# A change to a kernel

A Trainium2 kernel in Tile. Each change is traced through the code before it is run; then its result is given, and at the end why.

## The inputs

From the reference program:

~~~python
D_MODEL = 1024
BATCH = 1
SEQ = 1024
DEPTH = 2
N_MIXERS = 2
N_ATTN_LAYERS = (DEPTH + 1) // 2
N_POOL_LAYERS = DEPTH // 2
N_HEADS = 8
HEAD_DIM = D_MODEL // (2 * N_HEADS)
V_DIM = 2 * HEAD_DIM
QK_WIDTH = 2 * N_HEADS * HEAD_DIM
ROT_DIM = HEAD_DIM // 4
ROPE_THETA = 500000.0
Q_BLOCK = 128
SUBLN_EPS = 1e-5
POOL_WINDOWS = (2, 4, 8, 16)
N_POOL_GROUPS = len(POOL_WINDOWS)
POOL_GROUP_DIM = D_MODEL // N_POOL_GROUPS
N_GROUPS = 4
EXPERTS_PER_GROUP = 8
N_EXPERTS = N_GROUPS * EXPERTS_PER_GROUP
TOP_K = 2
D_EXPERT = D_MODEL // 2
MOE_BLOCK = 128
ROUTER_BIAS_SCALE = 0.01
DEEPNORM_ALPHA = (2 * DEPTH) ** 0.25
DEEPNORM_BETA = (8 * DEPTH) ** -0.25
LN_EPS = 1e-5
CHUNK = 64
EPS = 1e-6
ROPE_THETA_2 = 10000.0
RET_HEADS = 4
RET_HEAD_DIM = 64
RET_WIDTH = RET_HEADS * RET_HEAD_DIM
MLA_HEADS = 8
MLA_NOPE = 64
MLA_ROPE = 32
MLA_V = 64
MLA_WIDTH = MLA_HEADS * MLA_V
MLA_Q_RANK = 256
MLA_KV_RANK = 128
GLA_HEADS = 4
GLA_DK = 32
GLA_DV = 64
GLA_KWIDTH = GLA_HEADS * GLA_DK
def setup_inputs(seed=0):
    out = dict(first_inputs(seed))
    for name, value in second_inputs(seed + 1).items():
        if name != "x":
            out[name + "_2"] = value
    return out
def setup_inputs(seed=0):
    import zlib
    import numpy as np
    out = dict(_drawn_inputs(seed))
    spreads = {}
    factors = {'attn_lk1': 3.566,
     'attn_lq2': 4.2,
     'attn_sub_g': 4.379,
     'pool_scale': 6.112,
     'moe_b_grp_router': 6.973,
     'moe_b_exp_router': 5.045,
     'norm_w_2': 6.9,
     'ada_b_2': 2.87,
     'mla_q_norm_2': 8.0,
     'w_uq_2': 2.723,
     'mla_kv_norm_2': 8.0,
     'gla_b_g2_2': 8.0,
     'gla_norm_2': 8.0,
     'final_norm_2': 2.874}
    for name, (base, spread) in spreads.items():
        noise = np.random.default_rng([zlib.crc32(name.encode()), seed]).standard_normal(out[name].shape)
        drawn = base * np.exp(spread * noise) if base else spread * noise
        out[name] = jnp.asarray(drawn.astype(out[name].dtype))
    for name, factor in factors.items():
        out[name] = (out[name] * factor).astype(out[name].dtype)
    return out
~~~

## The kernel

This version passes the check below. Parts that the changes do not touch are left out, as marked.

~~~python
import math
from contextlib import ExitStack
import numpy as np
import concourse.bass as bass
import concourse.tile as tile
from concourse import mybir
from concourse.bass import ds
F32 = mybir.dt.float32
F32R = mybir.dt.float32r
BF16 = mybir.dt.bfloat16
I32 = mybir.dt.int32
AF = mybir.ActivationFunctionType
ALU = mybir.AluOpType
AX = mybir.AxisListType
PSUM = bass.MemoryType.PSUM
S = 1024
D = 1024
P = 128
NT = S // P
KD = D // P
NH = 8
# ... lines 22 to 53 left out
    same = ch[:, None] == ch[None, :]
# ... lines 55 to 57 left out
class Ctx:
# ... lines 59 to 61 left out
    def name(self, s):
        self.n += 1
        return f"{s}_{self.n}"
    def split(self, src, hi, lo, hi_eng="act"):
        nc = self.nc
        if hi_eng == "act":
            nc.scalar.activation(hi, src, AF.Copy)
        elif hi_eng == "dve":
            nc.vector.tensor_copy(hi, src)
        else:
            nc.gpsimd.tensor_copy(hi, src)
        (nc.gpsimd if hi_eng == "pool" else nc.vector).tensor_tensor(lo, src, hi.bitcast(F32), op=ALU.subtract)
# ... lines 74 to 78 left out
    def transpose_split(self, src, hi, lo, ps, scale=None):
        nc = self.nc
        for g in range(2):
            tp = ps.tile([P, 4, P], F32, tag="tp", name=self.name("tp"))
# ... lines 83 to 85 left out
    def load_raw(self, view, pool, tag):
        raw = pool.tile([P, 2048], F32, tag=tag, name=self.name("wraw"))
        a, b = view.shape[1:]
        raw = raw.rearrange("p (a b) -> p a b", b=b)
        self.nc.sync.dma_start(raw, view)
        return raw
    def split_w(self, raw, pool, tag, lo_eng=None):
        a, b = raw.shape[1:]
        w = pool.tile([P, 2, a, b], F32R, tag=tag, name=self.name("wcut"))
        hi, lo = w[:, 0], w[:, 1]
        self.nc.scalar.activation(hi, raw, AF.Copy)
        (lo_eng or self.nc.vector).tensor_tensor(lo, raw, hi.bitcast(F32), op=ALU.subtract)
# ... lines 98 to 102 left out
class Weights:
    def __init__(self, g, slots, cut):
        self.g, self.cut = g, cut
        self.use(slots)
    def use(self, slots, turn=0):
        self.slots, self.turn = slots, turn
    def load(self, view):
        raw = self.g.load_raw(view, *self.slots[self.turn % len(self.slots)])
        self.turn += 1
        return raw
    def split(self, raw, lo_eng=None):
        return self.g.split_w(raw, *self.cut, lo_eng)
def phase_qkv(g, x_in, v_sb, fill):
# ... lines 116 to 118 left out
    with tc.tile_pool(name="p1", bufs=1) as p1, tc.tile_pool(name="p1w", bufs=2) as pw, \
         tc.tile_pool(name="p1ps", bufs=2, space=PSUM) as ps:
# ... lines 121 to 131 left out
        for b in range(4):
            for wi, dst in ((0, qd), (1, kd)):
                c0 = wi * D + b * 256
                raw, first = piece(c0) if first is None else first, None
# ... lines 136 to 175 left out
            raw = piece(c0)
# ... lines 177 to 184 left out
class Attention:
# ... lines 186 to 212 left out
    def spare(self):
# ... lines 214 to 216 left out
    def load(self, h):
        g, nc, a = self.g, self.g.nc, self.g.a
        qk = self.qk[h] = []
        for m in range(2):
            r = 2 * h + m
            q, kh, kl = (self.pk[h % 2].tile([P, S], F32R, tag=f"{n}{m}", name=g.name(n)) for n in ("q", "kh", "kl"))
            nc.sync.dma_start(q.bitcast(F32), a["qd"][r].rearrange("s d t -> (s d) t"))
            for half in range(2):
                nc.sync.dma_start(kh[64 * half:64 * half + 64].bitcast(F32), a["kd"][r, 0])
                nc.sync.dma_start(kl[64 * half:64 * half + 64].bitcast(F32), a["kd"][r, 1])
            qk.append((q, kh, kl))
    def tile(self):
        return self.PS.tile([P, S], F32, tag="S", name=self.g.name("S"))
    def scores(self, h, i):
        g, nc, B = self.g, self.g.nc, self.g.nc.vector
# ... lines 232 to 263 left out
        B.scalar_tensor_tensor(f, sm[0], self.nlam, f, op0=ALU.mult, op1=ALU.mult)
# ... lines 265 to 314 left out
    def turn_out(self, h):
        nc, o = self.g.nc, self.oraw.pop(h)
        tp = self.tile()
# ... lines 318 to 320 left out
    def run(self, oT, fill):
        g, tc = self.g, self.g.tc
        self.oT = oT
        with tc.tile_pool(name="p2k", bufs=1) as pk, tc.tile_pool(name="p2c", bufs=1) as pc, tc.tile_pool(name="p2p", bufs=2) as self.pp, \
             tc.tile_pool(name="p2ps", bufs=4, space=PSUM) as self.PS:
            self.pk.append(pk)
            self.lambdas(pc)
            self.last = pc.tile([P, NT], F32, name="osq_last")
            st = {}
            order = (("long", 0, 0), ("long", 1, 1), ("short", 2, 2), ("short", 0, 0), ("long", 2, 1), ("short", 1, 1))
            for n in range(4 * NH + 2):
                for kind, step, lag in order:
                    u = n - lag
                    if not 0 <= u < 4 * NH:
                        continue
                    h, k = divmod(u, 4)
                    i = k if kind == "short" else 7 - k
                    if step == 0:
                        if kind == "long" and k == 0:
                            if h + 1 < NH:
                                self.load(h + 1)
                            self.oraw[h] = self.pp.tile([P, NT, P], F32, tag="oraw", name=g.name("oraw"))
                            self.s0[h] = self.pp.tile([P, NT], F32, tag="s0", name=g.name("s0"), bufs=3)
                            fill(h)
                        st[kind, u] = self.scores(h, i)
                    elif step == 1:
                        st[kind, u] = self.turn(st[kind, u], i)
                    else:
                        self.out(st.pop((kind, u)), h, i)
                        if kind == "short" and k == 3:
                            self.norm(h)
                if n % 4 == 3 and n >= 7:
                    self.turn_out(n // 4 - 1)
            self.turn_out(NH - 1)
ALPHA = 4.0 ** 0.25
def layer_norm(g, pool, z, dst, gb, eps=1e-5):
# ... lines 357 to 369 left out
def spread_norm(g, pool, z, gb, eps=1e-5):
# ... lines 371 to 384 left out
def load_gb(g, pool, tag, layer, n):
    gb = pool.tile([P, 2, D], F32, tag=tag, name=g.name("gb"))
    for j, a in enumerate((g.a["ln_g"], g.a["ln_b"])):
        g.nc.sync.dma_start(gb[:, j], a[layer, n:n + 1].broadcast_to([P, D]))
    return gb
class Moe:
    def __init__(self, g, layer, wp, pool, h, hd, yd):
        self.g, self.l, self.wp, self.rt, self.h, self.hd, self.yd = g, layer, wp, pool, h, hd, yd
# ... lines 393 to 400 left out
        wg, wu, wd = (a[n][layer] for n in ("moe_w_gate", "moe_w_up", "moe_w_down"))
        rows = lambda w, kb: w[kb * 512:kb * 512 + 512].rearrange("(k p) c -> p k c", p=P)
        cols = lambda w, n: w[:, n * 512:n * 512 + 512].rearrange("(k p) c -> p k c", p=P)
        self.views, self.raws = [], []
# ... lines 405 to 410 left out
        for _ in range(n):
# ... lines 412 to 416 left out
    def turn(self, t, ps, pool):
# ... lines 418 to 420 left out
        for q in range(2):
            tp = ps.tile([P, 4, P], F32, tag="tp", name=g.name("tp"))
# ... lines 423 to 429 left out
        lp = ps.tile([P, 512], F32, tag="tp", name=g.name("lp"))
# ... lines 431 to 436 left out
    def temp(self, pool, lead, T, trail, n, dt=F32):
        lead, trail = tuple(lead), tuple(trail)
# ... lines 439 to 441 left out
        return x[:, 0:math.prod(shape)].rearrange(f"p ({' '.join(names)}) -> p {' '.join(names)}", **dict(zip(names, shape)))
# ... lines 443 to 453 left out
    def route(self, t0, t1, pool, ps):
        g, nc = self.g, self.g.nc
        T, B = t1 - t0, nc.vector
        ts = slice(t0, t1)
        lg = self.lg[:, ts]
        if t0 == 0:
# ... lines 460 to 463 left out
            self.idx = pool.tile([P, 2, 32], I32, name=g.name("idx"))
            self.sg = pool.tile([P, 32], F32, name=g.name("sg"))
            self.sums(ps, "tb", bufs=2)
# ... lines 467 to 490 left out
        if t1 == NT:
            self.slots()
# ... lines 493 to 496 left out
        B.tensor_reduce(gp, gx, axis=AX.X, op=ALU.add)
# ... lines 498 to 502 left out
        B.tensor_scalar(dp, dl, 1.0, None, op0=ALU.add)
# ... lines 504 to 507 left out
        if t1 == NT:
# ... lines 509 to 518 left out
            self.nround = pool.tile([P, 1], I32, name=g.name("nround"))
            B.tensor_copy(self.nround, rn)
    def sums(self, ps, tag, **kw):
        self.tb, self.tg = (ps.tile([P, n, 32], F32, tag=tag, name=self.g.name("tb"), **kw) for n in (2, 1))
    def windows(self, pool, t0, t1):
        g, B, T, ts = self.g, self.g.nc.vector, t1 - t0, slice(t0, t1)
# ... lines 525 to 532 left out
        self.sum(self.tb, A, Bm[:, :, :, 0:2], t0, t1)
# ... lines 534 to 543 left out
    def slots(self):
        self.g.nc.vector.tensor_scalar(self.idx, self.tb, 2.0 * S, None, op0=ALU.add)
    def slot_gates(self):
        self.g.nc.vector.tensor_copy(self.sg, self.tg[:, 0])
    def gather(self, xg, idx):
        self.g.nc.gpsimd.indirect_dma_start(out=xg, out_offset=None, in_=self.hd,
            in_offset=bass.IndirectOffsetOnAxis(ap=idx, axis=0), bounds_check=S - 1, oob_is_err=False)
    def x_t(self, xg, pool, ps):
        g = self.g
        xh = pool.tile([P, KD, P], F32R, tag="xgh", name=g.name("xgh"))
        xl = pool.tile([P, KD, P], F32R, tag="xgl", name=g.name("xgl"))
        g.transpose_split(xg.rearrange("p (k d) -> p k d", d=P), xh, xl, ps)
        return xh, xl
    def gate_up(self, wg, wu, x, pool, ps, lo_eng=None):
        g, nc = self.g, self.g.nc
        acc = [ps.tile([P, 512], F32, tag=f"acc{j}", name=g.name("gu")) for j in range(2)]
        for kb in range(2):
            for j, w in enumerate((wg, wu)):
                if w is None:
                    wh, wl = self.next_w(lo_eng)
                else:
                    wh, wl = self.wp.split(self.wp.load(w[kb * 512:kb * 512 + 512].rearrange("(k p) c -> p k c", p=P)))
                for k in range(4):
                    kk = 4 * kb + k
                    g.mm3(acc[j], x[0][:, kk], x[1][:, kk], wh[:, k], wl[:, k], kk == 0, kk == KD - 1)
# ... lines 569 to 572 left out
    def down(self, wd, sg, gate, yidx, pool, ps, no_dep):
# ... lines 574 to 576 left out
        tp = ps.tile([P, 4, P], F32, tag="tp", name=g.name("tp"))
        sv = sg.rearrange("p (k d) -> p k d", d=P)
        for k in range(4):
            nc.tensor.transpose(tp[:, k], sv[:, k], g.ident)
        g.split(tp, hh, hl)
        y = pool.tile([P, D], F32, tag="yo", name=g.name("yo"))
        for n in range(2):
            if wd is None:
                wh, wl = self.next_w()
            else:
                wh, wl = self.wp.split(self.wp.load(wd[:, n * 512:n * 512 + 512].rearrange("(k p) c -> p k c", p=P)))
# ... lines 588 to 590 left out
            if n == 0:
                nc.scalar.activation(y[:, 0:512], acc, AF.Copy, scale=gate)
            else:
                nc.vector.tensor_scalar(y[:, 512:1024], acc, gate, None, op0=ALU.mult)
        st = nc.gpsimd.indirect_dma_start(out=self.yd, out_offset=bass.IndirectOffsetOnAxis(ap=yidx, axis=0), in_=y, in_offset=None,
                                          bounds_check=2 * S - 1, oob_is_err=False)
        if no_dep is not None:
# ... lines 598 to 604 stand in the diff
        with tc.tile_pool(name=g.name("moex"), bufs=1, **near) as xp, tc.tile_pool(name=g.name("moe"), bufs=2, **near) as pool, \
             tc.tile_pool(name=g.name("moeps"), bufs=2, space=PSUM, **near) as ps:
            xgs = [xp.tile([P, D], F32, name=g.name("xg")) for _ in range(2)]
            for x in xgs:
                nc.gpsimd.memset(x, 0.0)
            no_dep = []
            self.gather(xgs[0], self.idx[:, 0, 0:1])
            self.gather(xgs[1], self.idx[:, 0, 1:2])
            pend = None
# ... lines 614 to 621 stand in the diff
                    x = self.x_t(xgs[(e + 1) % len(xgs)], pool, ps)
                if pend is not None:
                    pe, psg = pend
# ... lines 625 to 630 stand in the diff
                self.sums(ps, "tp")
                for t0 in (0, 4):
                    self.gates(self.windows(self.rt, t0, t0 + 4), t0, t0 + 4)
                self.slots()
                self.slot_gates()
                with tc.For_i(0, 32, 1) as e:
                    ic = pool.tile([P, 2, 1], I32, tag="ic", name=g.name("ic"))
                    nc.vector.tensor_copy(ic, self.idx[:, :, ds(e, 1)])
                    gc = pool.tile([P, 1], F32, tag="gc", name=g.name("gc"))
                    nc.vector.tensor_copy(gc, self.sg[:, ds(e, 1)])
                    self.gather(xgs[0], ic[:, 0])
                    x = self.x_t(xgs[0], pool, ps)
                    one = lambda w: w[ds(e, 1)].rearrange("o r c -> (o r) c")
                    sg = self.gate_up(one(wg), one(wu), x, pool, ps)
                    self.down(one(wd), sg, gc, ic[:, 1], pool, ps, None)
    def combine(self, t, y, pool, gb):
        g, nc, z = self.g, self.g.nc, self.h[t]
        nc.sync.dma_start(y, self.yd.rearrange("(k t p) d -> t p k d", k=2, p=P)[t])
        nc.gpsimd.tensor_tensor(y[:, 0], y[:, 0], y[:, 1], op=ALU.add)
        nc.vector.scalar_tensor_tensor(z, z, ALPHA, y[:, 0], op0=ALU.mult, op1=ALU.add)
        spread_norm(g, pool, z, gb)
        return z
def consts(g, pool, tmp):
# ... lines 654 to 658 left out
    tri = tmp.tile([P, P], F32, name="tri_f")
# ... lines 660 to 667 left out
    nc.vector.tensor_scalar(g.rounds, g.iota[:, 0:8], 128.0, 128.0, op0=ALU.mult, op1=ALU.add)
    g.tcode = pool.tile([P, 2, NT, 2], F32, name="tcode")
    nc.sync.dma_start(g.tcode, a["tcode"])
    g.mhalf = pool.tile([P, 8], F32, name="mhalf")
    nc.vector.memset(g.mhalf, -0.5)
    g.mone = pool.tile([P, 8], F32, name="mone")
    nc.vector.memset(g.mone, -1.0)
# ... lines 675 to 681 stand in the diff
    with tc.tile_pool(name=g.name("pl"), **near) as pool, tc.tile_pool(name=g.name("plps"), space=PSUM, **near) as ps:
        def cut(t):
            ah, al = (pool.tile([P, KD, P], F32R, tag=tag, name=g.name(tag)) for tag in ("ah", "al"))
            n = KD // len(act)
            for ks in firsts if t == 0 else (order,):
                for j in range(len(act)):
                    k = [x for x in ks if x // n == j]
                    if k:
                        k0, k1 = min(k), max(k) + 1
                        g.split(act[j][:, k0 - j * n:k1 - j * n, t * P:t * P + P], ah[:, k0:k1], al[:, k0:k1])
            return ah, al
        def mm(acc, a, n, ks):
            for k in ks:
                wh, wl = W[2 * n + k // 4]
                g.mm3(acc, a[0][:, k], a[1][:, k], wh[:, k % 4], wl[:, k % 4], k == order[0], k == order[-1])
        a = cut(0)
        for t in range(NT):
            z = h[t]
            acc = [ps.tile([P, 512], F32, tag=f"acc{n}", name=g.name("acc"), bufs=1) for n in range(2)]
            nxt = cut(t + 1) if t + 1 < NT else None
            if t == NT - 2:
                released()
            if t == 0:
                for ks in firsts:
                    for n in range(2):
                        mm(acc[n], a, n, ks)
            for n in range(2):
                if t > 0:
                    mm(acc[n], a, n, order)
                    if n == 0:
                        hT = moe.turn(t - 1, ps, pool)
                    else:
                        moe.logits(t - 1, hT, ps)
                zn = z[:, n * 512:n * 512 + 512]
# ... lines 716 to 721 stand in the diff
        g.mm3(acc, wh[:, k, col:col + P], wl[:, k, col:col + P], xh[:, k], xl[:, k], k == 0, k == nk - 1)
class Pooling:
# ... lines 724 to 737 stand in the diff
        g = self.g
        acc = ps.tile([P, 512], F32, tag="acc", name=g.name("acc"))
        t_gemm(g, *w, m * P, *x[half], acc)
        g.nc.scalar.activation(self.chunk(gi, m)[:, half * 512:half * 512 + 512], acc, AF.Copy)
    def features(self, gi, m, pool):
        g, nc = self.g, self.g.nc
        w, u = 2 << gi, self.chunk(gi, m)
# ... lines 745 to 751 left out
        nc.vector.tensor_mul(first[:, :w], cur[:, :w], self.mavg[:, gi, :w])
# ... lines 753 to 755 left out
    def group(self, gi, ps):
        g, nc = self.g, self.g.nc
        ph, pl = (self.R.tile([P, 2, S], F32R, tag=tag, name=g.name("ph")) for tag in ("r6", "r7"))
        for m in range(2):
            g.split(self.chunk(gi, m), ph[:, m], pl[:, m])
        gh, gl = (x[:, 2 * gi:2 * gi + 2] for x in self.wg)
        for m in range(2):
            for half in range(2):
                acc = ps.tile([P, 512], F32, tag="acc", name=g.name("acc"))
                sl = slice(half * 512, half * 512 + 512)
                t_gemm(g, gh, gl, m * P, ph[:, :, sl], pl[:, :, sl], acc, 2)
# ... lines 767 to 772 stand in the diff
        nc.sync.dma_start(self.ls, a["pool_scale"].rearrange("o (k p) -> p (o k)", p=P))
        self.y = [self.H.tile([P, 4, S], F32, tag="wcut", name=g.name("yT")) for _ in range(2)]
        for half in range(2):
            for j in range(2):
                for m in range(2):
# ... lines 778 to 793 stand in the diff
        for j in (2, 3):
            self.group(self.order[j], ps)
def mod_rows(g, layer, blk, pool, buf, state):
    nc, a = g.nc, g.a
    if "c" not in state:
        c = pool.tile([P, KD], F32, tag="c", name="c_raw", bufs=1)
        nc.sync.dma_start(c, a["c_2"].rearrange("o (k p) -> p (o k)", p=P))
        ce = pool.tile([P, KD], F32, tag="ce", name="c_exp", bufs=1)
# ... lines 802 to 821 left out
def mod_store(g, md, pool, ps, state):
# ... lines 823 to 825 left out
    layer, sl, s = state.pop("sum")
    acc = ps.tile([P, 512], F32, tag="tp", name=g.name("mod"))
    nc.tensor.matmul(acc[0:1], state["one"], s, start=True, stop=True)
    b = pool.tile([1, 512], F32, tag="adab", name=g.name("adab"), bufs=1)
    nc.sync.dma_start(b, g.a["ada_b_2"][layer:layer + 1, sl])
    nc.vector.tensor_add(b, acc[0:1], b)
# ... lines 832 to 856 stand in the diff
        B.tensor_scalar(cs[:, 0], cs[:, 0], -2.0, 1.0, op0=ALU.mult, op1=ALU.add)
        B.tensor_scalar(cs[:, 1], cs[:, 1], cst[:, 2 + j:3 + j], None, op0=ALU.mult)
        nc.sync.dma_start(rd[j, :, :, sl].rearrange("a p t -> p a t"), cs)
class Second:
    def __init__(self, g, H, R, md, zd, mixd, rd, qrd, xnext):
        self.g, self.H, self.R = g, H, R
        self.md, self.zd, self.mixd, self.rd, self.qrd, self.xnext = md, zd, mixd, rd, qrd, xnext
    def pool(self, name, bufs, **kw):
        return self.g.tc.tile_pool(name=self.g.name(name), bufs=bufs, reuse_waits="tile", **kw)
    def h(self, shape, dtype=F32):
# ... lines 867 to 881 stand in the diff
        nc.scalar.activation(junk, x, AF.Square, accum_out=ss)
        nc.vector.tensor_scalar(ss, ss, 1.0 / D, 1e-6, op0=ALU.mult, op1=ALU.add)
        return g.rsqrt(pool, ss, [P, 1])
    def take_input(self, t, x, pool, hn=None):
        g, nc = self.g, self.g.nc
        hn = pool.tile([P, D], F32, tag="hn", name=g.name("hn")) if hn is None else hn
        rs = self.rms(x, hn, pool)
        nc.vector.scalar_tensor_tensor(hn, x, rs, self.mod[:, 0], op0=ALU.mult, op1=ALU.mult)
        nc.gpsimd.tensor_tensor(hn, hn, self.mod[:, 1], op=ALU.add)
        return hn
    def turn_input(self, t, hn, tp=None):
        g, nc = self.g, self.g.nc
        if tp is None:
            tp = self.PS.tile([P, S], F32, tag="tp", name=g.name("tp"))
        tp = tp.rearrange("p (k t) -> p k t", t=P)
        for k in range(KD):
            nc.tensor.transpose(tp[:, k], hn[:, k * P:k * P + P], g.ident)
        g.split(tp, *(x[:, :, t % 4 * P:t % 4 * P + P] for x in self.x2[t // 4]))
    def piece(self, c0):
        g, nc = self.g, self.g.nc
        raw = self.W.tile([P, KD, P], F32, tag="wraw", name=g.name("wraw"))
        if c0 is None:
            self.low_load(raw)
        else:
            nc.sync.dma_start(raw, g.a["w_in_2"][self.l][:, c0:c0 + P].rearrange("(k p) c -> p k c", p=P))
        wh = self.W.tile([P, KD, P], F32R, tag="whi", name=g.name("whi"))
        wl = self.W.tile([P, KD, P], F32R, tag="wlo", name=g.name("wlo"))
        g.split(raw, wh, wl)
        return wh, wl
    def next_piece(self):
        w = self.ahead
        self.todo = self.todo[1:]
        self.ahead = self.piece(self.todo[0]) if self.todo else None
        return w
    def tcol(self):
        wh, wl = self.next_piece()
        acc = self.ps("A")
        for half in range(2):
            t_gemm(self.g, wh, wl, 0, *self.x2[half], acc[:, half * 512:half * 512 + 512])
# ... lines 921 to 923 left out
    def natural(self, dst):
# ... lines 925 to 927 left out
        tp = self.ps("B").rearrange("p (t c) -> p t c", c=P)
        for t in range(NT):
            nc.tensor.transpose(tp[:, t], v[:, t * P:t * P + P], g.ident)
        nc.vector.tensor_copy(dst, tp)
    def first_tile(self):
        wh, wl = self.next_piece()
        acc = self.ps("A")
        for half in range(2):
            t_gemm(self.g, wh, wl, 0, *self.x2[half], acc[:, half * 512:half * 512 + 512])
            if half == 0:
                self.turn_input(NT - 1, self.last, self.ps("B"))
        return acc
    def rope64(self, acc, dst):
        g, B = self.g, self.g.nc.vector
        f, u = self.t4("ta"), self.t4("tb")
# ... lines 943 to 947 left out
    def low_load(self, raw):
        g, nc = self.g, self.g.nc
        nc.gpsimd.memset(raw, 0.0)
        wv = g.a["w_in_2"][self.l].rearrange("(k p) c -> p k c", p=P)
        for dc, sc, n in ((0, 2464, 16), (64, 1408, 32), (96, 1424, 16), (112, 1408, 16)):
            nc.sync.dma_start(raw[:, :, dc:dc + n], wv[:, :, sc:sc + n])
# ... lines 954 to 957 left out
    def store_mix(self, v, z, chunk):
        g, nc = self.g, self.g.nc
        nc.vector.tensor_mul(z, v, z)
        hi, lo = self.t4("tb"), self.t4("lo")
        g.split(z, hi.bitcast(F32R), lo.bitcast(F32R))
        nc.sync.dma_start(self.mixd[0, chunk * P:chunk * P + P], hi)
        nc.sync.dma_start(self.mixd[1, chunk * P:chunk * P + P], lo)
    def head_norm(self, mix, gain):
        g, nc = self.g, self.g.nc
        sq = [self.t4(tag) for tag in ("tb", "lo")]
        for c in range(2):
            nc.scalar.activation(sq[c], mix[:, c], AF.Square)
            ss = self.ps("B")
            for half in range(2):
                sl = slice(half * 512, half * 512 + 512)
# ... lines 973 to 976 left out
        for c in range(2):
            if gain is None:
# ... lines 979 to 983 left out
        B, G = nc.vector, nc.gpsimd
# ... lines 985 to 995 left out
            ps = self.ps("B")
# ... lines 997 to 1026 left out
        B = nc.vector
# ... lines 1028 to 1033 left out
        lp = self.ps("B")
# ... lines 1035 to 1039 left out
        B.tensor_scalar(la, lp, 0.0, None, op0=ALU.min)
# ... lines 1041 to 1043 left out
        cp = self.ps("B")
# ... lines 1045 to 1057 left out
        B.scalar_tensor_tensor(kl, gk, ks, kl, op0=ALU.mult, op1=ALU.mult)
        B.scalar_tensor_tensor(ken, gk, ks, en, op0=ALU.mult, op1=ALU.mult)
        B.scalar_tensor_tensor(kep, gk, ks, ep, op0=ALU.mult, op1=ALU.mult)
# ... lines 1061 to 1063 left out
        B, G = nc.vector, nc.gpsimd
# ... lines 1065 to 1075 left out
            ps1, ps2 = self.ps("B"), self.ps("B")
# ... lines 1077 to 1183 left out
        ss = self.ps("B")
# ... lines 1185 to 1197 left out
        r = self.ps("B")
        for half in range(2):
# ... lines 1200 to 1203 left out
    def mla(self, late, early):
        g, nc, a, l = self.g, self.g.nc, self.g.a, self.l
        B = nc.vector
# ... lines 1207 to 1212 left out
        for k in range(2):
            raw = early.tile([P, 8, 96], F32, tag="uw", name=g.name("uq"))
# ... lines 1215 to 1231 left out
        acc_tile = lambda: self.PS.tile([P, S], F32, tag="S", name=g.name("S"))
# ... lines 1233 to 1239 left out
        for grp in range(2):
# ... lines 1241 to 1245 left out
            nc.sync.dma_start(self.qrd[0, grp], hi)
            nc.sync.dma_start(self.qrd[1, grp], u)
# ... lines 1248 to 1252 left out
        g.split(self.lowcum[64:96, 0], kr[0], kr[1])
# ... lines 1254 to 1256 left out
        def heads(pair):
# ... lines 1258 to 1260 left out
            for half in range(2):
                sl = slice(half * 512, half * 512 + 512)
                w2 = lambda w: w[:, 2 * pair:2 * pair + 2].rearrange("p h d -> p (h d)")
                g.mm3(acc[:, sl], w2(wk[0]), w2(wk[1]), kvlat[:, 0, sl], kvlat[:, 1, sl], True, True)
            for q in range(2):
                g.split(acc[64 * q:64 * q + 64], ks[q][0:64, 0], ks[q][0:64, 1])
            acc = qgemm(wq, pair * P)
            for q in range(2):
# ... lines 1269 to 1272 left out
                for j in range(2):
                    nc.sync.dma_start(qs[q][64:96, j].bitcast(F32), self.qrd[j, h // 4, 32 * (h % 4):32 * (h % 4) + 32])
# ... lines 1275 to 1283 left out
        on = {}
        todo = []
        for pair in range(4):
            for j in range(16):
                i = j // 2 % 4 if j % 2 else 7 - j // 2 % 4
                todo.append((2 * pair + (j + j // 8) % 2, i))
        st = {}
        for n in range(len(todo) + 4):
            if n < len(todo):
                h, i = todo[n]
                if n % 16 == 0:
                    on[h // 2] = late.tile([P, S], F32, tag="on", name=g.name("on"))
                ks, qs = sets[h // 2]
                st[n] = self.attend_scores(qs[h % 2], ks[h % 2], i, early, late)
            if n >= 4:
                h, i = todo[n - 4]
                self.attend_out(st.pop(n - 4), i, h, v_sb, on[h // 2])
                if (n - 4) % 16 == 15:
                    pair = h // 2
                    z = t4("z")
                    nc.sync.dma_start(z, self.zd[pair * P:pair * P + P])
# ... lines 1305 to 1309 left out
            if n % 16 == 3 and n < 64:
                self.load_out(n // 16, late)
    def attend_scores(self, qs, ks, i, pool, late):
        g, nc = self.g, self.g.nc
        B = nc.vector
        n = (i + 1) * P
        small = i < 4
        s = (self.PSs if small else self.PS).tile([P, 512 if small else S], F32, tag="S", name=g.name("S"))
# ... lines 1318 to 1329 left out
        p = late.tile([P, 512], F32, tag="ps", name=g.name("ps"), bufs=2) if small else self.t4("p")
# ... lines 1331 to 1333 left out
        return [s, p, late]
# ... lines 1335 to 1347 left out
    def attend_out(self, st, i, h, v_sb, on):
        nc = self.g.nc
        s, pT, _ = st
# ... lines 1351 to 1355 left out
    def load_out(self, piece, pool):
# ... lines 1357 to 1361 left out
        for q in range(2):
            raw = pool.tile([P, 2, 512], F32, tag="z", name=g.name("wo"), bufs=1)
            r0 = kb * 512 + q * 256
            nc.sync.dma_start(raw, a["w_out_2"][l][r0:r0 + 256, n * 512:n * 512 + 512].rearrange("(k p) c -> p k c", p=P))
            g.split(raw, hi[:, 2 * q:2 * q + 2], lo[:, 2 * q:2 * q + 2], "pool")
        self.wo.append((hi, lo))
    def load_mix(self, t, pool):
        g, nc = self.g, self.g.nc
        m = pool.tile([P, 2, KD, P], F32R, tag="mx", name=g.name("mx"))
        for a0, a1 in ((0, 5), (6, 8), (5, 6)) if t < 2 else ((0, 8),):
            for j in range(2):
                nc.sync.dma_start(m[:, j, a0:a1].bitcast(F32), self.mixd[j, a0 * P:a1 * P, t * P:t * P + P].rearrange("(k p) t -> p k t", p=P))
        return m
    def output(self, t, x, m, gt, d):
        g, nc = self.g, self.g.nc
        acc = self.PS.tile([P, S], F32, tag="acc", name=g.name("acc"))
        order = (0, 1, 2, 3, 4, 6, 7, 5)
        for n in range(2):
            for k in order:
# ... lines 1381 to 1384 left out
    def weights(self):
        self.wes = ExitStack()
        self.W = self.wes.enter_context(self.pool("W2", 2))
    def layer(self, l, xres, finish):
# ... lines 1389 to 1392 left out
        with self.pool("mla", 1) as late, self.pool("mle", 1) as early, self.pool("mlps", 2, space=PSUM) as self.PSs, self.pool("mlpb", 3, space=PSUM) as self.PS:
            self.mla(late, early)
        self.weights()
        with self.pool("ox", 2) as pool, self.pool("om", 2) as pm, self.pool("oc", 1) as pc, self.pool("oxps", 2, space=PSUM) as self.PS:
            hn = [pool.tile([P, D], F32, tag="hn", name=g.name("hn"))]
            x = pool.tile([P, D], F32, tag="x", name=g.name("x"))
            ms = [self.load_mix(t, pm) for t in range(2)]
            gt = pc.tile([P, D], F32, tag="gt", name=g.name("gt"))
            for t in range(NT):
                if t > 0:
                    hn.append(pool.tile([P, D], F32, tag="hn", name=g.name("hn")))
                    x = pool.tile([P, D], F32, tag="x", name=g.name("x"))
                if t > 1:
                    ms.append(self.load_mix(t, pm))
                nc.sync.dma_start(x, xres[t * P:t * P + P])
# ... lines 1408 to 1414 stand in the diff
                    continue
                nc.sync.dma_start(self.xnext[t * P:t * P + P], x)
                self.take_input(t, x, pool, hn[t])
                if t > 0:
                    self.turn_input(t - 1, hn[t - 1])
            self.last = hn[NT - 1]
def b2_consts(g, pool, tmp):
    nc, a = g.nc, g.a
    def load(name, shape):
        t = pool.tile(shape, F32, name="c_" + name)
        nc.sync.dma_start(t, a[name])
        return t
    g.r_dm = load("r_dm", [P, 4, P])
    g.r_kw = load("r_kw", [P, 4])
    g.r_qw = load("r_qw", [P, 2, P])
    g.r_sd = load("r_sd", [P, 2])
    g.bones = load("bones", [P, P])
    g.tri16 = load("tri16", [P, P])
    g.gmask = load("gmask", [P, 2, P])
# ... lines 1434 to 1438 left out
    qm = tmp.tile([P, P], F32, name="qm_f")
# ... lines 1440 to 1445 left out
INPUTS = ["x", "attn_w_qkv", "attn_w_o", "attn_lq1", "attn_lk1", "attn_lq2", "attn_lk2", "attn_sub_g", "pool_w_in",
          "pool_w_grp", "pool_scale", "pool_w_out", "ln_g", "ln_b", "moe_w_grp_router", "moe_b_grp_router",
# ... lines 1448 to 1450 left out
def program(tc, a, out):
    nc = tc.nc
    g = Ctx(tc, a)
    dram = lambda name, shape: nc.dram_tensor(name, shape, F32).ap()
    a["qd"], a["kd"] = dram("qd", (16, 2, 64, S)), dram("kd", (16, 2, 64, S))
    hd, h2d, yd = dram("hd", (S, D)), dram("h2d", (S, D)), dram("yd", (2 * S, D))
    hd1, yd1 = dram("hd1", (S, D)), dram("yd1", (2 * S, D))
    md, zd, mixd, rd = dram("md", (2, 3 * D)), dram("zd", (512, S)), dram("mixd", (2, D, S)), dram("rd", (2, 2, P, S))
    qrd = dram("qrd", (2, 2, P, S))
    x1d, x2d = dram("x1d", (S, D)), dram("x2d", (S, D))
    x_in, out = a["x"][0], out[0]
    lam_init = 0.8 - 0.6 * math.exp(0.0)
    pool_of = lambda name, **kw: tc.tile_pool(name=g.name(name), bufs=1, **kw)
    rows = lambda ap, t: ap[t * P:t * P + P]
    with pool_of("const") as cp, ExitStack() as r2:
        with pool_of("tmp") as tmp:
            consts(g, cp, tmp)
        near = lambda name, bufs, **kw: tc.tile_pool(name=g.name(name), bufs=bufs, reuse_waits="tile", **kw)
        right, st = ExitStack(), ExitStack()
        with pool_of("pk0") as pk, pool_of("v") as vp:
            v_sb = vp.tile([P, NT, D], F32, name="v_sb")
# ... lines 1472 to 1474 left out
            def fill(j, pool, ps):
                for x in blocks[j]:
                    mod_store(g, md, pool, ps, state)
                    mod_rows(g, x // 6, x % 6, pool, at.spare, state)
                if j == 10:
                    mod_store(g, md, pool, ps, state)
                elif j == 11:
                    at.load(0)
            phase_qkv(g, x_in, v_sb, fill)
            oT = right.enter_context(near("o", 1, side="right")).tile([P, NH, S], F32, name="oT")
            ex = ExitStack()
            ep, raws = ex.enter_context(near("ex", 4, side="right")), []
            at.run(oT, lambda h: raws.append(g.load_raw(proj_piece(a["attn_w_o"][0], h - 4), ep, "w")) if h >= 4 else None)
        H, R = r2.enter_context(near("H", 4)), r2.enter_context(near("R", 1))
        cut, slots = (H, "wcut"), [(R, f"r{j}") for j in range(4, 8)]
        W = [g.split_w(raw, *cut) for raw in raws]
        ex.close()
        hs = [R.tile([P, 2, D], F32, tag=f"r{j}", name=f"h{j}") for j in range(4)]
# ... lines 1493 to 1495 left out
        wp = Weights(g, slots[:3], cut)
        with near("rt", 1) as rt:
            moe = Moe(g, 0, wp, rt, h, hd, yd)
            gb = load_gb(g, R, "r7", 0, 0)
            moe.prefetch(3)
            def released():
# ... lines 1502 to 1523 stand in the diff
                def out_piece(pool, tag):
                    W.append(g.split_w(wp.load(proj_piece(a["pool_w_out"][0], len(W))), pool, tag))
                pooling.run(x2, pool, ps, lambda: out_piece(*cut))
            w1 = ExitStack()
            wx = w1.enter_context(near("wo", 2, side="right"))
            out_piece(wx, "w")
            out_piece(wx, "w")
            out_piece(*cut)
        wp.use(slots[:3])
        with near("rt1", 1) as rt:
            moe1 = Moe(g, 1, wp, rt, h, hd1, yd1)
            gb = load_gb(g, R, "r7", 1, 0)
            moe1.prefetch(3)
# ... lines 1537 to 1555 stand in the diff
                    L.turn_input(t, hn)
            L.last = hn
        def finish(t, x, y, pool):
            if t == 0:
                L.fn = pool.tile([P, D], F32, tag="fn", name="fn", bufs=1)
                nc.sync.dma_start(L.fn, a["final_norm_2"][None, :].broadcast_to([P, D]))
            rs = L.rms(x, y, pool)
            nc.vector.scalar_tensor_tensor(y, x, rs, L.fn, op0=ALU.mult, op1=ALU.mult)
            nc.sync.dma_start(rows(out, t), y)
        L.layer(0, x1d, None)
        L.layer(1, x2d, finish)
        L.wes.close()
def kernel(**inputs):
# ... lines 1569 to 1579 left out
    out = nc.dram_tensor("out_0_dram", (1, S, D), F32, kind="ExternalOutput").ap()
# ... lines 1581 to 1584 left out
~~~

## The check

Each version is built for the chip and then run in the instruction-level simulator with its race detector on. The run must end, and the outputs must be finite and agree with the reference within bounds. A version can fail by a data race, a semaphore race, a deadlock, NaN or inf, wrong values, a read of memory that it has not written, or a refusal by the build. The simulator fills memory that was never written with NaN and refuses most reads of bytes that still belong to an earlier tile. Tile gives a tile its slot at its first write; tiles of one tag take their slots in the order in which the code first writes them, while other ready work may be reordered; a deadlock over slots is found when the kernel is built.

## Change 1, to the kernel above

~~~diff
--- before.py
+++ after.py
@@ -598,7 +598,7 @@
             for o in no_dep:
                 g.tc.declare_no_dep(st.ins, o.ins, reason="other rows")
             no_dep.append(st)
-    def run(self, fill=None):
+    def run(self, spare, ahead):
         g, nc, tc, a, l = self.g, self.g.nc, self.g.tc, self.g.a, self.l
         wg, wu, wd = a["moe_w_gate"][l], a["moe_w_up"][l], a["moe_w_down"][l]
         near = dict(reuse_waits="tile")
@@ -614,8 +614,6 @@
             x = self.x_t(xgs[0], pool, ps)
             for e in range(32):
                 sg = self.gate_up(None, None, x, pool, ps, None if e else nc.gpsimd)
-                if fill is not None:
-                    fill(e, xp)
                 if e + 2 < 32:
                     self.gather(xgs[(e + 2) % len(xgs)], self.idx[:, 0, e + 2:e + 3])
                 if e + 1 < 32:
@@ -625,6 +623,8 @@
                     self.down(None, psg, self.sg[:, pe:pe + 1], self.idx[:, 1, pe:pe + 1], pool, ps, no_dep)
                 pend = (e, sg)
             self.down(None, pend[1], self.sg[:, 31:32], self.idx[:, 1, 31:32], pool, ps, no_dep)
+            ahead()
+            self.wp.use(spare)
             nr = nc.values_load(self.nround[0:1, 0:1], min_val=0, max_val=7, skip_runtime_bounds_check_because="a count of comparisons")
             with tc.For_i(0, nr, 1):
                 nc.vector.tensor_scalar(self.pos, self.pos, -float(P), None, op0=ALU.add)
@@ -675,7 +675,7 @@
 def proj_piece(w, j):
     n, kb = divmod(j, 2)
     return w[kb * 512:kb * 512 + 512, n * 512:n * 512 + 512].rearrange("(k p) c -> p k c", p=P)
-def proj_ln(g, W, act, order, late, h, gb, moe, released):
+def proj_ln(g, W, act, order, late, h, gb, moe, released, fill=None):
     nc, tc = g.nc, g.tc
     near = dict(bufs=2, reuse_waits="tile")
     firsts = (order[:-late], order[-late:])
@@ -716,6 +716,8 @@
                 nc.vector.scalar_tensor_tensor(zn, zn, ALPHA, acc[n], op0=ALU.mult, op1=ALU.add)
             layer_norm(g, pool, z, z, gb)
             a = nxt
+            if fill is not None:
+                fill(t, pool)
         moe.logits(NT - 1, moe.turn(NT - 1, ps, pool), ps)
 def t_gemm(g, wh, wl, col, xh, xl, acc, nk=KD):
     for k in range(nk):
@@ -724,14 +726,12 @@
     order = (3, 2, 1, 0)
     def __init__(self, g, wp, H, R):
         self.g, self.wp, self.H, self.R = g, wp, H, R
-        self.raws = [self.load(gi) for gi in self.order[:2]]
-    def load(self, gi):
+    def load(self, gi, tag):
         a = self.g.a
-        return self.wp.load(a["pool_w_grp"][0].rearrange("g (c p) d -> p (g c) d", p=P) if gi is None else
-                            a["pool_w_in"][0][:, gi * 256:gi * 256 + 256].rearrange("(k p) c -> p k c", p=P))
+        return self.g.load_raw(a["pool_w_grp"][0].rearrange("g (c p) d -> p (g c) d", p=P) if gi is None else
+                            a["pool_w_in"][0][:, gi * 256:gi * 256 + 256].rearrange("(k p) c -> p k c", p=P), self.R, tag)
     def start(self):
-        self.ws = [self.wp.split(self.raws.pop(0)) for _ in range(2)]
-        self.raws += [self.load(self.order[2]), self.load(None)]
+        self.ws = [self.wp.split(self.load(gi, tag)) for gi, tag in zip(self.order, ("r4", "r5"))]
     def chunk(self, gi, m):
         return self.y[gi // 2][:, 2 * (gi % 2) + m]
     def gemm(self, gi, m, half, w, x, ps):
@@ -767,6 +767,7 @@
                 nc.scalar.activation(self.chunk(gi, m)[:, sl], acc, AF.Copy, scale=self.ls[:, 2 * gi + m:2 * gi + m + 1])
     def run(self, x, pool, ps, after):
         g, nc, a = self.g, self.g.nc, self.g.a
+        raws = [self.load(self.order[2], "r7"), self.load(None, "r5")]
         self.mavg = pool.tile([P, 4, 16], F32, name="mavg")
         nc.sync.dma_start(self.mavg, a["mavg"])
         self.ls = pool.tile([P, KD], F32, name="ls")
@@ -778,16 +779,15 @@
                     self.gemm(self.order[j], m, half, self.ws[j], x, ps)
                     if half == 1:
                         self.features(self.order[j], m, pool)
-        w = self.wp.split(self.raws.pop(0))
-        self.wg = self.wp.split(self.raws.pop(0))
-        self.raws.append(self.load(self.order[3]))
+        w, self.wg = (self.wp.split(raw) for raw in raws)
+        raw = self.load(self.order[3], "r4")
         for j in (2, 3):
             for m in range(2):
                 for half in range(2):
                     self.gemm(self.order[j], m, half, w, x, ps)
                 self.features(self.order[j], m, pool)
             if j == 2:
-                w = self.wp.split(self.raws.pop(0))
+                w = self.wp.split(raw)
             else:
                 after()
             self.group(self.order[j - 2], ps)
@@ -832,25 +832,25 @@
     nc.sync.dma_start(md[layer:layer + 1, sl], b)
 def rope_tables(g, pool, rd, part):
     nc, a = g.nc, g.a
-    B, n = nc.vector, S // 16
-    cst = pool.tile([P, 4], F32, tag="rc_c", name=g.name("ropec"))
+    B, n = nc.vector, S // 4
+    cst = pool.tile([P, 4], F32, tag="rc_c", name=g.name("ropec"), bufs=1)
     nc.sync.dma_start(cst[:, 0:2], a["inv"])
     nc.sync.dma_start(cst[:, 2:4], a["rsgn"])
     sl = slice(part * n, part * n + n)
-    pi = pool.tile([P, n], I32, tag="rc_i", name=g.name("posi"))
+    pi = pool.tile([P, n], I32, tag="rc_i", name=g.name("posi"), bufs=1)
     nc.sync.dma_start(pi, a["positions_2"][:, sl].broadcast_to([P, n]))
-    pf = pool.tile([P, n], F32, tag="rc_f", name=g.name("posf"))
+    pf = pool.tile([P, n], F32, tag="rc_f", name=g.name("posf"), bufs=1)
     B.tensor_copy(pf, pi)
     for j in range(2):
-        an = pool.tile([P, n], F32, tag="rc_a", name=g.name("an"))
+        an = pool.tile([P, n], F32, tag="rc_a", name=g.name("an"), bufs=1)
         B.tensor_scalar(an, pf, cst[:, j:j + 1], None, op0=ALU.mult)
-        q = pool.tile([P, n], F32, tag="rc_n", name=g.name("nn"))
+        q = pool.tile([P, n], F32, tag="rc_n", name=g.name("nn"), bufs=1)
         B.tensor_scalar(q, an, 1.0 / (2 * math.pi), 12582912.0, op0=ALU.mult, op1=ALU.add)
         B.tensor_scalar(q, q, 12582912.0, None, op0=ALU.subtract)
         for cc in (6.28125, 4059.0 / 2 ** 21, 2 * math.pi - 6.28125 - 4059.0 / 2 ** 21):
             B.scalar_tensor_tensor(an, q, -cc, an, op0=ALU.mult, op1=ALU.add)
         B.tensor_scalar(an, an, 3.1415925, -3.1415925, op0=ALU.min, op1=ALU.max)
-        cs = pool.tile([P, 2, n], F32, tag="rc_o", name=g.name("cs"))
+        cs = pool.tile([P, 2, n], F32, tag="rc_o", name=g.name("cs"), bufs=1)
         nc.scalar.activation(cs[:, 1], an, AF.Sin)
         nc.scalar.activation(cs[:, 0], an, AF.Sin, scale=0.5)
         B.tensor_mul(cs[:, 0], cs[:, 0], cs[:, 0])
@@ -867,15 +867,16 @@
         return self.H.tile(shape, dtype, tag="wcut", name=self.g.name("h"))
     def r(self, j, shape, dtype=F32):
         return self.R.tile(shape, dtype, tag=f"r{j}", name=self.g.name("r"))
-    def start_layer(self, l, pool, tmp=None):
-        g, nc = self.g, self.g.nc
-        self.x2 = [[self.h([P, KD, 512], F32R) for part in range(2)] for half in range(2)]
-        self.mod = pool.tile([P, 2, D], F32, tag="mod", name=g.name("mod"), bufs=1)
-        nw = (tmp or pool).tile([P, D], F32, tag="hn", name=g.name("nw"))
+    def load_mod(self, l, pool, tag, tmp, ttag):
+        g, nc = self.g, self.g.nc
+        self.mod = pool.tile([P, 2, D], F32, tag=tag, name=g.name("mod"))
+        nw = tmp.tile([P, D], F32, tag=ttag, name=g.name("nw"))
         nc.sync.dma_start(self.mod[:, 0], self.md[l:l + 1, D:2 * D].broadcast_to([P, D]))
         nc.sync.dma_start(self.mod[:, 1], self.md[l:l + 1, 0:D].broadcast_to([P, D]))
         nc.sync.dma_start(nw, g.a["norm_w_2"][l:l + 1].broadcast_to([P, D]))
         nc.vector.scalar_tensor_tensor(self.mod[:, 0], self.mod[:, 0], 1.0, nw, op0=ALU.add, op1=ALU.mult)
+    def start_layer(self):
+        self.x2 = [[self.h([P, KD, 512], F32R) for part in range(2)] for half in range(2)]
     def rms(self, x, junk, pool):
         g, nc = self.g, self.g.nc
         ss = pool.tile([P, 1], F32, tag="ss", name=g.name("ss"))
@@ -1408,7 +1409,8 @@
                 if t == 0:
                     nc.sync.dma_start(gt, self.md[l:l + 1, 2 * D:3 * D].broadcast_to([P, D]))
                     if finish is None:
-                        self.start_layer(l + 1, pc, pool)
+                        self.load_mod(l + 1, pc, "mod", pool, "hn")
+                        self.start_layer()
                 self.output(t, x, ms[t], gt, hn[t])
                 if finish is not None:
                     finish(t, x, hn[t], pool)
@@ -1502,22 +1504,23 @@
                 right.close()
                 wp.use(slots[:3] + [(right.enter_context(near("wx", 1, side="right")), "w")] + slots[3:], 3)
                 moe.prefetch(1)
-            proj_ln(g, W, [oT], tuple(range(8)), 1, h, gb, moe, released)
-            moe.run(lambda e, pool: rope_tables(g, pool, rd, e // 2) if e % 2 == 0 else None)
+            proj_ln(g, W, [oT], tuple(range(8)), 1, h, gb, moe, released, lambda t, pool: rope_tables(g, pool, rd, t) if t < 4 else None)
+            pooling = Pooling(g, wp, H, R)
+            def ahead():
+                pooling.start()
+                gbs.append(load_gb(g, R, "r6", 0, 1))
+            gbs = []
+            moe.run([wp.slots[3], slots[3]], ahead)
             right.close()
         wp.use(slots[:2])
-        pooling = Pooling(g, wp, H, R)
         with near("pm", 2) as pool, near("pmps", 4, space=PSUM) as ps:
             with near("hT", 1, side="right") as tp:
                 x2 = [[tp.tile([P, KD, 512], F32R, name=f"pool_{half}{part}") for part in range(2)] for half in range(2)]
                 with near("cb0ps", 2, space=PSUM) as tps:
-                    gb = load_gb(g, R, "r6", 0, 1)
                     for t in range(NT):
-                        if t % 4 == 0:
-                            ys = [H.tile([P, 2, 2, D], F32, tag="wcut", name=g.name("y")) for _ in range(2)]
-                        if t == 4:
-                            pooling.start()
-                        z = moe.combine(t, ys[t // 2 % 2][:, t % 2], pool, gb)
+                        if t % 2 == 0:
+                            y = H.tile([P, 2, 2, D], F32, tag="wcut", name=g.name("y"))
+                        z = moe.combine(t, y[:, t % 2], pool, gbs[0])
                         sl = slice(t % 4 * P, t % 4 * P + P)
                         g.transpose_split(z.rearrange("p (k d) -> p k d", d=P), *(x[:, :, sl] for x in x2[t // 4]), tps)
                 W = []
@@ -1537,19 +1540,18 @@
             order = tuple(2 * gi + m for gi in pooling.order for m in range(2))
             proj_ln(g, W, pooling.y, order, 2, h, gb, moe1, lambda: None)
             w1.close()
-            with near("wx1", 1, side="right") as wx:
+            with near("wx1", 1) as wx:
                 wp.use(slots[:3] + [(wx, "w")] + slots[3:], 3)
-                moe1.run()
+                gbs, L = [], Second(g, H, R, md, zd, mixd, rd, qrd, x2d)
+                moe1.run([(wx, "w"), slots[0]], lambda: (gbs.append(load_gb(g, R, "r6", 1, 1)), L.load_mod(0, R, "r7", R, "r5")))
         cp2 = r2.enter_context(pool_of("const2", side="right"))
         with pool_of("tmp2", side="right") as tmp:
             b2_consts(g, cp2, tmp)
-        L = Second(g, H, R, md, zd, mixd, rd, qrd, x2d)
         L.weights()
         with L.pool("cb1", 2) as pool, L.pool("cb1ps", 2, space=PSUM) as L.PS:
-            gb = load_gb(g, R, "r6", 1, 1)
-            L.start_layer(0, pool)
+            L.start_layer()
             for t in range(NT):
-                x = moe1.combine(t, R.tile([P, 2, D], F32, tag=("r4", "r5", "r7")[t % 3], name=g.name("y")), pool, gb)
+                x = moe1.combine(t, R.tile([P, 2, D], F32, tag=("r4", "r5")[t % 2], name=g.name("y")), pool, gbs[0])
                 nc.sync.dma_start(rows(x1d, t), x)
                 hn = L.take_input(t, x, pool)
                 if t < NT - 1:
~~~

### Trace

1. Hunks, in order.
 - `Moe.run` takes `spare, ahead`. The `fill(e, xp)` call goes, and `ahead()` and `self.wp.use(spare)` come before `values_load`.
 - `proj_ln` gains `fill`, called after `layer_norm` on its own pool.
 - `Pooling` loads by explicit R tag: r4, r5 in `start`; r7, r5, then r4 in `run`.
 - `rope_tables` has 4 parts of 256 columns, each tile `bufs=1`.
 - `start_layer` is divided into `load_mod` (tags as arguments) and `start_layer` (only `self.x2`).
 - `layer` calls both.
 - `program`: pooling is started and its gb (r6) loaded in `ahead`; the first combine uses one `y` per two tiles; `wx1` moves to the default side; `L` is built early; gb goes to r6, mod to r7, nw to r5; the second combine alternates r4, r5.

2. Which slots do the expert weights of block 0 end on? `moe.prefetch(3)` fills r4, r5, r6. `released` sets the list [r4, r5, r6, wx, r7] with turn 3, so raw k stands in entry k mod 5. Each expert takes four gate/up pieces and two down pieces, 192 in all. The last five are 187 (r6), 188 (wx), 189 (r7), 190 (r4), 191 (r5). All are split before the last `down` ends, and `ahead()` stands after that call. `next_w` and `prefetch` are partly left out, so that they stop at the last view is not printed.

3. `moe.run([wp.slots[3], slots[3]], ahead)`: is index 3 really wx? The argument is evaluated after `proj_ln`, where `if t == NT - 2: released()` has replaced the list. Entry 3 is (wx, "w"), and `slots[3]` is (R, "r7"). The fallback loop therefore loads only into wx and r7. `ahead` writes r4 and r5 (pool weights) and r6 (gb). The sets are disjoint, so gb survives the loop.

4. H has four "wcut" slots of 2*2048*4 = 16 KiB. `pooling.start()` splits two pieces, held until the pooling gemms. Can the loop run on two slots? In `gate_up` each piece is split, used by four `mm3` calls and dropped; `down` is the same with its two pieces. One live piece suffices, two allow overlap. Nothing in the loop holds three, so no slot cycle arises. The raw tags have one slot each, and each raw is dead after its split.

5. First combine: `if t % 2 == 0: y = H.tile([P, 2, 2, D])`, 4096 floats = 16 KiB. `y[:, t % 2]` is [P,2,D], what `combine` fills. t=0 and 1 use the first tile, t=4 and 5 the third, t=6 and 7 the fourth. Both halves are DMA-written before reading. Two H slots are free beside `self.ws`, and the third tile waits for the first, whose readers are the combines of t=0,1. No cycle. `gbs[0]` was appended in `ahead` from (0, 1), the same layer and norm as before.

6. Pooling run. Order is (3,2,1,0), so `chunk(gi)` first writes `y[1]` (gi 3, 2) and later `y[0]`. H first writes after the combines, up to `after()`: y[1], w (order[2]), wg, y[0], then w (order[3]). Slots: ws0, ws1, y[1], w make four. wg takes ws0's slot once group 3's gemms end, y[0] takes ws1's. The next w waits for the order[2] gemms, which the code issues before it. Closes.
 R tags: r7 gets order[2] after the loop's raws, r5 gets `None` after the order[1] raw. r4 gets order[3] after the order[0] raw. `group` then writes r6 and r7: r6 waits for the last combine's gb read, r7 for the split of order[2], both earlier. Is `ws[j]` paired rightly? `zip(self.order, ("r4","r5"))` gives order[0], order[1]; `self.gemm(self.order[j], m, half, self.ws[j], x, ps)` agrees.

7. Out pieces: `wp.use(slots[:2])` restarts at turn 0 and pooling no longer advances it, so they land r4, r5, r4, r5. The first waits for the split of order[3], issued at j == 2, before `after()` at j == 3. `proj_piece(..., len(W))` still numbers 0 to 3. Next, `moe1.prefetch(3)` takes r4, r5, r6 and gb takes r7: every older tile there has had its last read.

8. Rope tables: does `fill` cover rd? t = 0..3 with n = 256 writes columns 0-255, 256-511, 512-767, 768-1023, all 1024. Each element has the same arithmetic. `bufs=1` serialises parts and j=0/1. `an` and `cs` of j=1 wait for the reads and the store of j=0, which depend on nothing later. Engines are unchanged: VectorE, ScalarE and an SBUF-to-DRAM DMA.
 Space: pi, pf, an, q at 1 KiB each and cs at 2 KiB add about 6 KiB while oT (32 KiB) still stands. Known: H 64, R 64, oT 32, ah/al 16, giving 176 KiB, with 6 more 182. The Trainium skill gives about 208 KiB usable. Constants, the rt pool and the temporaries of `turn` and `layer_norm` are left out, so the total cannot be formed. This stays a real but unproven risk.

9. Block 1 of experts: the list is again [r4, r5, r6, wx1, r7] with turn 3, so the tail of step 2 holds. `spare` is [(wx,"w"), (R,"r4")]. The lambda writes r6 (gb), r7 (mod) and r5 (nw). None is a loop tag. H slots are untouched here, since `start_layer` is called only later. `md` is stored in `phase_qkv`, long before `load_mod` reads it, and `norm_w_2` is an input. `L` exists before the lambda runs, and its constructor only stores names.

10. wx1 on the default side: it opens after rt1 and before the pools of `run`, and closes before rt1, so nesting holds. `w1` on the right is closed before. const2 then opens on the right where no pool stands; bytes formerly held by left pools are covered by the pool reuse waits.

11. Second combine: y is on r4 and r5 alternately, [P,2,D] = 8 KiB. r4's last tile is a loop or expert raw, r5's is nw, read once by the `scalar_tensor_tensor` in `load_mod`. r7 no longer appears in the rotation, so mod stays for `take_input` at t = 0..7. `self.r(7, ...)` in layer 0, if used, waits for those reads; none depends on layer 0, since `turn_input` of the last tile reads hn only.

12. In `layer`, `load_mod(l + 1, pc, "mod", pool, "hn")` gives the same pools and tags. pc has one buffer, as the removed `bufs=1`. nw again comes between hn[0] and hn[1] in creation, and is read before `output` at t=0. The missing `bufs=1` changes nothing for pc, and R also has one.

13. Weighing: every tile moved ahead of the loop has a writer before its reader and a tag outside the loop's spare pair. The riskiest new access is the read of `gbs[0]` and `ws` across the fallback loop, closed by `self.wp.use(spare)` together with two free H slots. The main remaining doubt is the SBUF room for the rope tiles beside oT, which would be a build refusal. The forecast is a pass.

Verdict before the run: it passes the check (chance of passing: 80 in 100).

### Result

The version deadlocked.

~~~text
DeadlockException: Deadlock detected!
Tile wraw_2119_12092 (needed by I-12093, InstDMACopy from kernel.py::90) is waiting for a slot of tag 'r4' of pool 'R_939' (bufs=1); all of that tag's slots are held by wraw_2093_11803.
Tile wraw_2140_12215 (needed by I-12216, InstDMACopy from kernel.py::90) is waiting for a slot of tag 'r5' of pool 'R_939' (bufs=1); all of that tag's slots are held by wraw_2062_11519.
Tile wcut_1979_11123 (needed by I-11021, BassTileLoopBlock from kernel.py::629) is waiting for a slot of tag 'wcut' of pool 'H_938' (bufs=4); only 2 of that tag's slots are held (by wcut_1960_11003, wcut_1962_11008), but this control-flow block can't start until as many are free as its body uses.
If the tiles on a line above must be live at the same time, raise bufs= for their tag or give some of them another tag.
  line 1583, in kernel: with tile.TileContext(nc) as tc:
~~~

## Trying a fix

The third line is the fault: the block of line 629, `with tc.For_i(0, nr, 1):`, cannot start until as many `wcut` slots are free as its body uses. The body splits six pieces, four in `gate_up` and two in `down`, which claims all four of H's slots; step 4 counted live pieces instead. The two held, wcut_1960 and wcut_1962, are likely the pieces of `self.ws = [self.wp.split(...)]`, which `ahead` moved before the loop. Their gemms need x2, combined from `yd` that the loop writes, so neither side moves. The r4 and r5 lines are likely later weight loads stuck behind this. A repair must leave H free at the loop: keep the two loads early in r4 and r5, and split after `moe.run`. Block 1 holds no `wcut`.

~~~diff
--- before.py
+++ after.py
@@ -732,5 +732,5 @@
                             a["pool_w_in"][0][:, gi * 256:gi * 256 + 256].rearrange("(k p) c -> p k c", p=P), self.R, tag)
     def start(self):
-        self.ws = [self.wp.split(self.load(gi, tag)) for gi, tag in zip(self.order, ("r4", "r5"))]
+        self.ws = [self.load(gi, tag) for gi, tag in zip(self.order, ("r4", "r5"))]
     def chunk(self, gi, m):
         return self.y[gi // 2][:, 2 * (gi % 2) + m]
@@ -1514,4 +1514,5 @@
             right.close()
         wp.use(slots[:2])
+        pooling.ws = [wp.split(raw) for raw in pooling.ws]
         with near("pm", 2) as pool, near("pmps", 4, space=PSUM) as ps:
             with near("hT", 1, side="right") as tp:
~~~

No H tile then lives across either fallback loop, so four slots can be free. The raws stay in r4 and r5, which the loop, on wx and r7, leaves alone. The splits come after the loop's tiles in the order of the tag, so they cannot take its slots first; two slots remain for the combine's `y`. The SBUF room for the rope tiles beside oT is still unproven, as is the rest of the new order. A pass is likelier than not. Chance of passing: 80 in 100.

The patched version passed the check.

The pass confirms that, with the two splits moved behind `moe.run`, the loop can start, and that the rope tiles fit; the patched version was not run on a chip. Nothing but these two splits moved, so the run bears out that they were the two held tiles, and the r4 and r5 waits went with them. The patch cures the fault for the check. The early loads stay; only the early split is given up. "A repair must leave H free at the loop" is too strict: the block needs as many free slots as its body uses, and the message also offers more `bufs` for the tag. "claims all four of H's slots" is inferred: the message shows only that the body needs more than two.

## Why change 1 failed

The deciding rule stands in the message: a loop block starts only when as many slots of a tag are free as its body uses, however few of them need be live at one moment. A tile that is first written before the block and last read after it counts against those slots for the whole loop.

Before the change, `pooling.start()` ran at `t == 4` of the combine, after the loop, so the lines shown carried no pool weight on `wcut` across it.

On a chip. The build stops while the instructions are being ordered, so no program exists and nothing reaches a chip.

The trace in hindsight. Step 4 is where it went wrong: "One live piece suffices, two allow overlap. Nothing in the loop holds three, so no slot cycle arises." It counted pieces live at one moment, as in straight-line code, and assumed without checking that a loop block takes its slots one at a time.

The printed code showed the danger: `self.ws` crosses `tc.For_i`, is read only after it, and shares its tag with the splits of the body.

Step 13 repeats the error in "closed by `self.wp.use(spare)` together with two free H slots". `use(spare)` moves only the raw loads; it leaves `self.cut` on H. Step 3's sets are disjoint as it says, but they cover only the raw loads and gb, not `wcut`.

The SBUF doubt of step 8 was not what stopped this build. The patched version leaves the rope tiles as the change made them, and it built.

To carry over. When a change makes tiles live across a `tc.For_i`, count every tag the loop body allocates, cut tiles as well as raw ones. Check that as many slots as the block uses are free before it starts, not only as many as are live at once inside it.
